# A change to a kernel

A Trainium2 kernel in raw Bass. Each change is traced through the code before it is run; then its result is given, and at the end why.

## The inputs

From the reference program:

~~~python
D_MODEL = 2048
BATCH = 1
SEQ = 512
DEPTH = 2
CHUNK = 64
Q_BLOCK = 2 * CHUNK
N_A = (DEPTH + 1) // 2
N_B = DEPTH - N_A
D_RNN = 5 * D_MODEL // 4
LRU_BLOCKS = 10
LRU_BW = D_RNN // LRU_BLOCKS
CONV_W = 4
LRU_C = 8.0
N_HEADS = 16
HEAD_DIM = 128
D_ATTN = N_HEADS * HEAD_DIM
EPS = 1e-6
kernel_name = "hawk_stickbreak_yoco_trunk"
_drawn_inputs = setup_inputs
def setup_inputs(seed: int = 0) -> dict:
    key = jax.random.key(seed)
    ks = jax.random.split(key, 20)
    def nrm(k, shape, scale):
        return jax.random.normal(k, shape, jnp.float32) * scale
    x = nrm(ks[0], (BATCH, SEQ, D_MODEL), 1.0)
    a_norm = 1.0 + nrm(ks[1], (N_A, D_MODEL), 0.01)
    a_w_in = nrm(ks[2], (N_A, D_MODEL, 2 * D_RNN), D_MODEL ** -0.5)
    a_conv_w = nrm(ks[3], (N_A, CONV_W, D_RNN), CONV_W ** -0.5)
    a_conv_b = nrm(ks[4], (N_A, D_RNN), 0.01)
    a_w_r = nrm(ks[5], (N_A, LRU_BLOCKS, LRU_BW, LRU_BW), LRU_BW ** -0.5)
    a_b_r = nrm(ks[6], (N_A, D_RNN), 0.01)
    a_w_i = nrm(ks[7], (N_A, LRU_BLOCKS, LRU_BW, LRU_BW), LRU_BW ** -0.5)
    a_b_i = nrm(ks[8], (N_A, D_RNN), 0.01)
    u = jax.random.uniform(ks[9], (N_A, D_RNN), jnp.float32, minval=0.9, maxval=0.999)
    a_root = u ** (1.0 / LRU_C)
    a_lambda = jnp.log(a_root) - jnp.log1p(-a_root)
    a_w_out = nrm(ks[10], (N_A, D_RNN, D_MODEL), D_RNN ** -0.5)
    kv_norm = 1.0 + nrm(ks[11], (D_MODEL,), 0.01)
    w_kv = nrm(ks[12], (D_MODEL, 2 * D_ATTN), D_MODEL ** -0.5)
    b_norm = 1.0 + nrm(ks[13], (N_B, D_MODEL), 0.01)
    b_w_in = nrm(ks[14], (N_B, D_MODEL, 2 * D_ATTN), D_MODEL ** -0.5)
    b_w_out = nrm(ks[15], (N_B, D_ATTN, D_MODEL), D_ATTN ** -0.5)
    final_norm = 1.0 + nrm(ks[16], (D_MODEL,), 0.01)
    return {
        "x": x, "a_norm": a_norm, "a_w_in": a_w_in, "a_conv_w": a_conv_w,
        "a_conv_b": a_conv_b, "a_w_r": a_w_r, "a_b_r": a_b_r, "a_w_i": a_w_i,
        "a_b_i": a_b_i, "a_lambda": a_lambda, "a_w_out": a_w_out,
        "kv_norm": kv_norm, "w_kv": w_kv, "b_norm": b_norm, "b_w_in": b_w_in,
        "b_w_out": b_w_out, "final_norm": final_norm,
    }
def setup_inputs(seed=0):
    import zlib
    import numpy as np
    out = dict(_drawn_inputs(seed))
    spreads = {}
    factors = {'a_norm': 8.0,
     'a_b_r': 8.0,
     'a_b_i': 8.0,
     'kv_norm': 8.0,
     'b_norm': 8.0,
     'final_norm': 5.808}
    for name, (base, spread) in spreads.items():
        noise = np.random.default_rng([zlib.crc32(name.encode()), seed]).standard_normal(out[name].shape)
        drawn = base * np.exp(spread * noise) if base else spread * noise
        out[name] = __import__('jax').numpy.asarray(drawn.astype(out[name].dtype))
    for name, factor in factors.items():
        out[name] = (out[name] * factor).astype(out[name].dtype)
    return out
~~~

## The kernel

This version passes the check below. Parts that the changes do not touch are left out, as marked.

~~~python
from contextlib import ExitStack
import concourse.bass as bass
from concourse import mybir
F32 = mybir.dt.float32
F32R = mybir.dt.float32r
ACT = mybir.ActivationFunctionType
ALU = mybir.AluOpType
AX = mybir.AxisListType
P = 128
S = 512
D = 2048
R = 2560
KD = D // P
KR = R // P
TT = S // P
HEADS = 16
PAIRS = HEADS // 2
BLOCKS = 10
EPS = 1e-6
LRU_C = 8.0
SCALE = float(P) ** -0.5
RING = 4
AHEAD = 12
LOOK = AHEAD - RING
TURN = 10
N1, N2, N3, N4 = 36, 20, 24, 64
B1, B2, B3 = BLOCKS // 2, KD // 4, PAIRS // 2
U1 = 0
U2 = U1 + N1 * B1
U3 = U2 + N2 * B2
U4 = U3 + N3 * PAIRS
UEND = U4 + N4
C_CONV, C_CB, C_BR, C_BI, C_LAM, C_GKV, C_GB, C_GA = 0, 80, 100, 120, 140, 160, 176, 192
NC = 208
# ... lines 35 to 47 left out
VG, VP = 2, KD // 2
NO = 7 * VP
VOPS = VG * NO
VRING, AHEAD_V = 6, 5
# ... lines 52 to 60 stand in the diff
        return g, o // 2, ("p1", "p6")[o % 2]
    if o < 4 * VP:
# ... lines 63 to 74 stand in the diff
    with ExitStack() as ctx:
        def sb(name, shape, dt=F32, scope=ctx):
            return scope.enter_context(nc.sbuf_tensor(name, shape, dt))
        def gap(name, size, scope=ctx):
            sb(name, [P, size // 4], F32, scope)
        def sem(name):
            return ctx.enter_context(nc.semaphore(name))
        ident = sb("ident", [P, P])
        ones = sb("ones", [P, P])
        cT = sb("cT", [P, NC])
# ... lines 85 to 88 left out
        diag = sb("diag", [P, TT, P])
# ... lines 90 to 92 left out
        gap("after_small", LINE_GAP)
        rb = sb("rb", [P, S])
        stage = sb("stage", [P, RING, 512])
        w_hi = sb("w_hi", [P, RING, 512], F32R)
        w_lo = sb("w_lo", [P, RING, 512], F32R)
        x_hi = sb("x_hi", [P, KD, S], F32R)
        x_lo = sb("x_lo", [P, KD, S], F32R)
# ... lines 100 to 106 stand in the diff
            xraw = sb("xraw", [P, TT, D], F32, mem0)
            rows_a = sb("rows_a", [P, P], F32, mem0)
            rows_b = sb("rows_b", [P, P], F32, mem0)
            rows_g = sb("rows_g", [P, P], F32, mem0)
        with ExitStack() as mem1:
# ... lines 112 to 119 left out
        with ExitStack() as mem12:
            gap("below_y", 38 * 1024, mem12)
            with ExitStack() as mem_y:
                y_hi = sb("y_hi", [P, KR, S], F32R, mem_y)
                y_lo = sb("y_lo", [P, KR, S], F32R, mem_y)
                with ExitStack() as mem2:
# ... lines 126 to 140 stand in the diff
            o_lo = sb("o_lo", [P, HEADS, S], F32R, mem34)
            x1_f = sb("x1_f", [P, 4, S], F32, mem34)
            with ExitStack() as mem3:
                q_hi = sb("q_hi", [P, 2, S], F32R, mem3)
# ... lines 145 to 170 left out
        w_used = sem("w_used")
# ... lines 172 to 213 left out
        sg_ready = sem("sg_ready")
        qk_f = sem("qk_f")
        qk_hi_ready = sem("qk_hi_ready")
        qk_lo_ready = sem("qk_lo_ready")
# ... lines 218 to 229 stand in the diff
        p6_taken = sem("p6_taken")
        u2_ready = sem("u2_ready")
        u3_ready = sem("u3_ready")
        c22_ready = sem("c22_ready")
# ... lines 234 to 262 left out
        def f(ap):
            return ap.bitcast(F32)
        def gain_column(phase, j):
            if phase == 1:
                return C_GA + 2 * (j % 18 % 8) if j % 18 < 16 else None
            if phase == 3:
                return (C_GKV if j // 8 % 3 == 1 else C_GB) + 2 * (j % 8)
# ... lines 270 to 272 left out
        def ahead(phase, n, last, q):
            u = q + AHEAD
            if u < n or not last:
                return phase, u % n, u
            return NEXT[phase], u - n, u
        def s_high(which, i):
# ... lines 279 to 290 stand in the diff
            return ((w_hi[:, slot, :], w_lo[:, slot, :]) if slot < RING else
# ... lines 292 to 297 stand in the diff
        def _(sp):
            def load(src, j, first, u):
                if not first:
                    sp.wait_ge(lo_ready, u - RING + 1)
                dst = stage[:, j % RING, :]
                if src.shape[0] == 2 * P:
                    dst = dst.rearrange("p (k c) -> p k c", k=2)
                    src = src.rearrange("(k p) c -> p k c", p=P)
                sp.dma_start(dst, src).then_inc(stage_full[j % RING], 16)
            def at(col, width=256):
                return bass.ds(col if isinstance(col, int) else sp.snap(col), width)
            def src1(n, j):
                j = j % 18
                if j >= 16:
                    w = a_w_r if j == 16 else a_w_i
                    return w[0, at(n, 1), :, :].rearrange("a r c -> (a r) c")
                return a_w_in[0, 256 * (j % 8):256 * (j % 8) + 256, at(n * 256 + (j // 8) * R)]
# ... lines 315 to 318 left out
            def rows_of(dst, first, src, signal):
                sp.dma_start(dst[first:first + src.shape[0], :], src).then_inc(signal, 16)
            def load_x(c):
                a, b = P * X_CHUNKS[c], P * X_CHUNKS[c + 1]
                sp.dma_start(xraw[:, :, a:b], x_v[:, :, a:b]).then_inc(x_in[c], 16)
# ... lines 324 to 327 left out
            load(src1(0, 0), 0, True, 0)
            load_x(0)
            for c in range(1, 4):
                load_x(c)
                load(src1(0, c), c, True, c)
            load_x(4)
            for dst, first, src in ((rows_a, 0, a_conv_w.rearrange("a k (t p) -> (a k t) p", p=P)),
                                    (rows_a, 80, by_tile(a_conv_b)), (rows_a, 100, by_tile(a_b_r)),
                                    (rows_b, 0, by_tile(a_b_i)), (rows_b, 20, by_tile(a_lambda)),
# ... lines 337 to 347 stand in the diff
                    load(a_w_out[0, rows:rows + 256, at(it * 512 + 256 * (j // 10))], j, False,
                         it * N2 + (U2 + j))
            V_STORES = ([(t, 0) for t in (0, 1)] + [(t, 1) for t in (2, 3)] + [(t, 0) for t in (2, 3)]
                        + [(t, 1) for t in (0, 1)])
            def v_store(g):
                for n, (t, h) in enumerate(V_STORES):
                    if n < 2:
                        sp.wait_ge(c11_taken, 2 * g + n + 1)
                    else:
# ... lines 357 to 400 stand in the diff
                if j == V_LOAD:
                    sp.wait_ge(v_stored, 16 * 8 * VG)
                    v_load(0)
            with sp.Fori(1, PAIRS) as it:
                for j in range(N3):
                    load(src3(it, j), j, False, it * N3 + (U3 + j))
                    if j == V_LOAD:
                        sp.wait_ge(pv_done, it * 2)
                        v_load(it)
            for j in range(N4):
                if j < U_HALF:
                    k, c = j % KD, j // KD
                    src = b_w_out[0, P * k:P * k + P, 512 * c:512 * c + 512]
                else:
                    k, c = 2 * (j % 8), 6 + (j - U_HALF) // 8
                    src = b_w_out[0, P * k:P * k + 2 * P, 256 * c:256 * c + 256]
                load(src, j, False, U4 + j)
                if j == 14:
                    sp.wait_ge(o_lo_ready, 1 + HEADS)
                    g_row = final_norm.rearrange("(a n) -> a n", a=1)
                    sp.dma_start(g_fin[:, :], g_row.to_broadcast([P, D])).then_inc(g_fin_in, 16)
            o_v = out.rearrange("b (t p) n -> (b t) p n", p=P)
            for t in range(TT):
                for half, scaled in ((1, scaled_b), (0, scaled_a)):
                    sp.wait_ge(scaled, t + 1)
                    c = D // 2 * half
                    sp.dma_start(o_v[t, :, c:c + D // 2], x2[:, t, c:c + D // 2]).then_inc(stored, 16)
            sp.wait_ge(stored, 16 * 2 * TT)
        @block.tensor
        def _(pe):
# ... lines 431 to 499 left out
            V_LEFT = {"p1": (x_hi, x_lo, 0, 0, (2, 3)), "p2": (x_hi, x_lo, 1, 0, (2, 3)),
                      "p4": (x_hi, x_lo, 1, 256, (4, 5))}
            V_SUM = {"p6": (S2, (0, 1)), "p7": (S3, (4, 5)), "p5": (S1, (6, 7)), "p3": (S4, (6, 7))}
# ... lines 503 to 537 left out
            def token_sums():
                pe.wait_ge(acc_step, 2 + KD)
                pe.wait_ge(p6_taken, 2)
                for t in range(TT):
                    mm = pe.matmul(ps[0][:, t:t + 1], acc[:, P * t:P * t + P], ones[:, 0:1],
                                   start=True, stop=True)
                mm.then_inc(stat_ready, 1)
# ... lines 545 to 654 left out
        def _(act):
            def split_hi(phase, j, slot):
                col = gain_column(phase, j)
# ... lines 658 to 660 left out
                nc.scalar.activation(w_hi[:, slot, 0:256], stage[:, slot, 0:256], ACT.Identity,
                                     scale=cT[:, col:col + 1])
                nc.scalar.activation(w_hi[:, slot, 256:512], stage[:, slot, 256:512], ACT.Identity,
                                     scale=cT[:, col + 1:col + 2]).then_inc(hi_ready, 1)
# ... lines 665 to 669 left out
            def hi_at(phase, n, base, it, last, q):
                ph, j, off = ahead(phase, n, last, q)
                slot = off % RING
                first = base + off - slot
# ... lines 674 to 700 left out
            def work1(it, pos):
# ... lines 702 to 711 left out
                if pos in range(18, 26) or pos in range(36, 44):
# ... lines 713 to 724 left out
                    if rel == 1:
                        for m in range(2):
                            act.wait_ge(ri_ready, it * 8 + (4 * b + m + 1))
                            nc.scalar.activation(tbuf[:, m, :], rbuf[:, m, :], ACT.Tanh,
                                                 scale=c_pos[:, bass.ds(t0 + m, 1)])
                        for m in range(2):
                            nc.scalar.activation(abuf[:, m, :], rbuf[:, m, :], ACT.Exp,
                                                 scale=c_neg[:, bass.ds(t0 + m, 1)]).then_inc(a_ready, 1)
# ... lines 733 to 748 left out
            with act.Fori(0, B1 - 1) as it:
                body1(it, False)
            body1(B1 - 1, True)
            def work2(it, pos):
                for b in range(2):
                    if pos == 10 * b + 11:
                        for m in range(2):
                            act.wait_ge(res_step, it * 8 + (4 * b + m + 3))
                            nc.scalar.copy(x_hi[:, bass.ds(it * 4 + (2 * b + m), 1), :],
                                           x1[:, m:m + 1, :]).then_inc(x1_hi_ready, 1)
# ... lines 759 to 803 stand in the diff
                act.wait_ge(s_step, 4 * VP)
                act.wait_ge(sq_ready, KD)
                for t in range(2):
                    nc.scalar.copy(u2[:, t, :], ps[t][:, :]).then_inc(p6_taken, 1)
            def take_c11(g):
                act.wait_ge(op_used, OPERAND[g, VP - 1, "p2"] + 1)
# ... lines 810 to 812 left out
                for t in range(2):
                    nc.scalar.activation(v_f[:, t, 0:512], ps[2 + t][:, :], ACT.Identity,
                                         scale=rs_tok[:, t:t + 1]).then_inc(c11_taken, 1)
            def scale(t, h):
                one = v_f[:, t, 512 * h:512 * h + 512]
                return nc.scalar.activation(one, one, ACT.Identity, scale=rs_tok[:, t:t + 1]).then_inc(v_taken, 1)
            def scale_c22(g):
                act.wait_ge(c11_taken, 2 * g + 2)
                act.wait_ge(c22_ready, 2 * g + 2)
                for t in (2, 3):
                    scale(t, 1)
            def scale_c21(g):
                for t in (2, 3):
                    act.wait_ge(c21_ready, 2 * g + t - 1)
                    scale(t, 0)
            def scale_c12(g):
                for t in (0, 1):
# ... lines 830 to 839 stand in the diff
                            sum_hi(which, i)
                if q == STAT_AT + AHEAD_V + 1:
                    act.wait_ge(sqrt_in, 2)
                    nc.scalar.activation(small[:, 1, :], small[:, 1, :], ACT.Sqrt).then_inc(sqrt_out, 1)
                g, o = divmod(q, NO)
                if o == 2 * VP + AHEAD_V - 1:
                    take_p6(g)
                if g:
                    if o == 3:
                        take_c11(g - 1)
                    if o == 5:
                        scale_c22(g - 1)
                    if o == 7:
                        scale_c21(g - 1)
                    if o == 9:
                        scale_c12(g - 1)
            def body2(it, last):
                for q in range(N2):
                    if not last or q + AHEAD < N2:
# ... lines 859 to 866 stand in the diff
                    if last and q == LOOK + 4:
                        value_step(4)
                    if last and q == LOOK + 5:
                        value_step(5)
                        value_step(6)
            with act.Fori(0, B2 - 1) as it:
                body2(it, False)
            body2(B2 - 1, True)
            for q in range(7, VOPS):
                value_step(q)
            for j in range(AHEAD):
                if j < RING:
                    act.wait_ge(op_used, VOPS - RING + j + 1)
# ... lines 880 to 888 left out
            def sticks(it, half, h, tiles):
                for i in tiles:
# ... lines 891 to 893 left out
                    nc.scalar.activation(keep[:, K_OFF[i]:K_OFF[i] + n], ps[bank][:, c:c + n], ACT.Sigmoid,
                                         scale=-SCALE).then_inc(sig_ready, 1)
                    nc.scalar.activation(wgt[:, W_OFF[i]:W_OFF[i] + n], ps[bank][:, c:c + n], ACT.Sigmoid,
                                         scale=SCALE).then_inc(sig_ready, 1)
# ... lines 898 to 960 left out
            for t in range(TT):
# ... lines 962 to 967 left out
                nc.scalar.activation(x2[:, t, 0:D // 2], x2[:, t, 0:D // 2], ACT.Identity,
                                     scale=rs_tok[:, t:t + 1]).then_inc(scaled_a, 1)
        @block.vector
        def _(dve):
# ... lines 972 to 976 left out
            def lo(phase, j, slot, u):
                dve.wait_ge(hi_ready, u + 1)
                col = gain_column(phase, j)
# ... lines 980 to 1002 left out
            def diagonals():
                for t in range(TT):
                    ins = nc.vector.tensor_scalar(diag[:, t, :], ident[:, :], rs_tok[:, t:t + 1], None, ALU.mult)
# ... lines 1006 to 1056 left out
            def work1(it, pos):
                for b in range(2):
# ... lines 1059 to 1065 left out
                    if rel in (9, 10):
                        for tap in (0, 1) if rel == 9 else (2, 3):
                            for m in range(2):
                                wc = cT[:, bass.ds(t0 + (C_CONV + KR * tap + m), 1)]
                                src = xbp[:, m, tap:tap + S]
                                if tap == 0:
                                    dve.wait_ge(xb_taken, t0 + (m + 1))
                                    ins = nc.vector.tensor_scalar(xc[:, m, :], src, wc,
                                                                  cT[:, bass.ds(t0 + (C_CB + m), 1)],
                                                                  ALU.mult, ALU.add)
                                else:
                                    dve.wait_ge(conv_step, it * 16 + (8 * b + 2 * tap - 1 + m))
                                    ins = nc.vector.scalar_tensor_tensor(xc[:, m, :], src, wc, xc[:, m, :],
                                                                         ALU.mult, ALU.add)
                                ins.then_inc(conv_step, 1)
# ... lines 1081 to 1090 left out
                    if rel == 20:
                        for m in range(2):
                            dve.wait_ge(a2_ready, t0 + (m + 1))
                            nc.vector.scalar_tensor_tensor(tbuf[:, m, :], rbuf[:, m, :], 1.0, tbuf[:, m, :],
                                                           ALU.add, ALU.mult).then_inc(expm1_ready, 1)
# ... lines 1096 to 1099 left out
                    if rel == 22:
# ... lines 1101 to 1105 left out
                        for m in range(2):
                            dve.wait_ge(u_ready, t0 + (m + 1))
                            nc.vector.tensor_tensor_scan(rbuf[:, m, :], abuf[:, m, :], tbuf[:, m, :], 0.0,
                                                         ALU.mult, ALU.add).then_inc(h_ready, 1)
                    if rel == 23:
                        for m in range(2):
# ... lines 1112 to 1120 stand in the diff
            with dve.Fori(0, B1 - 1) as it:
                body1(it, False)
            body1(B1 - 1, True)
            def work2(it, pos):
                for b in range(2):
                    if pos == 10 * b + 10:
                        dve.wait_ge(w_used, it * N2 + (U2 + 10 * b + 10))
                        dve.wait_ge(acc_step, it * 4 + (2 * b + 2))
                        for part in range(2):
                            for m in range(2):
                                tile = bass.ds(it * 4 + (2 * b + m), 1)
                                if part == 0:
                                    sums = ps[4 * b + m][:, :].rearrange("p (a n) -> p a n", a=1)
                                    ins = nc.vector.tensor_tensor(x1[:, m:m + 1, :], sums,
                                                                  f(x_hi[:, tile, :]), ALU.add)
                                else:
                                    dve.wait_ge(res_step, it * 8 + (4 * b + m + 1))
                                    ins = nc.vector.tensor_tensor(x1[:, m:m + 1, :], x1[:, m:m + 1, :],
                                                                  f(x_lo[:, tile, :]), ALU.add)
                                ins.then_inc(res_step, 1)
                    if pos == 10 * b + 12:
                        for m in range(2):
                            tile = bass.ds(it * 4 + (2 * b + m), 1)
# ... lines 1144 to 1185 stand in the diff
                nc.vector.tensor_tensor(s_lo[:, which, i, :], s_raw[:, which, i, :], f(s_high(which, i)),
                                        ALU.subtract).then_inc(s_lo_ready[which], 1)
            def make_u2(g):
                for t in range(2):
                    dve.wait_ge(p6_taken, 2 * g + t + 1)
                    nc.vector.tensor_tensor(u2[:, t, :], u2[:, t, :], ps[2 + t][:, :],
                                            ALU.add).then_inc(u2_ready, 1)
            def make_u3(g):
                dve.wait_ge(op_used, OPERAND[g, VP - 1, "p7"] + 1)
                if g:
                    dve.wait_ge(v_stored, 16 * 8 * g)
                for t in range(2):
                    dve.wait_ge(u2_ready, 2 * g + t + 1)
                    nc.vector.tensor_tensor(v_f[:, 2 + t, 512:1024], u2[:, t, :], ps[4 + t][:, :],
                                            ALU.add).then_inc(u3_ready, 1)
            def make_c22(g):
                dve.wait_ge(op_used, OPERAND[g, VP - 1, "p5"] + 1)
                for t in range(2):
                    dve.wait_ge(u3_ready, 2 * g + t + 1)
                    nc.vector.tensor_tensor(v_f[:, 2 + t, 512:1024], v_f[:, 2 + t, 512:1024], ps[6 + t][:, :],
                                            ALU.subtract).then_inc(c22_ready, 1)
            def make_c21(g):
                dve.wait_ge(op_used, OPERAND[g, VP - 1, "p4"] + 1)
                for t in range(2):
                    nc.vector.tensor_tensor(v_f[:, 2 + t, 0:512], u2[:, t, :], ps[4 + t][:, :],
                                            ALU.add).then_inc(c21_ready, 1)
            def make_c12(g):
                dve.wait_ge(op_used, OPERAND[g, VP - 1, "p3"] + 1)
                for t in range(2):
# ... lines 1215 to 1227 stand in the diff
                if o == 4 * VP + AHEAD_V - 1:
                    make_u3(g)
                if o == 4 * VP + AHEAD_V:
                    make_c22(g)
                if g and o == AHEAD_V - 1:
                    make_c21(g - 1)
                if g and o == AHEAD_V:
                    make_c12(g - 1)
                if q == STAT_AT + AHEAD_V + 1:
                    dve.wait_ge(stat_ready, 1)
                    rsqrt(ps[0][:, 0:TT], small[:, 0, :], small[:, 1, :], small[:, 2, :], rs_tok[:, :], 2)
                    diagonals()
                if q == SPREAD_AT + AHEAD_V + 2:
                    take_rb(2, ps[1])
            def body2(it, last):
                for q in range(N2):
                    if not last or q + AHEAD < N2:
# ... lines 1245 to 1252 stand in the diff
                    if last and q == LOOK + 4:
                        value_step(4)
                    if last and q == LOOK + 5:
                        value_step(5)
                        value_step(6)
            with dve.Fori(0, B2 - 1) as it:
                body2(it, False)
            body2(B2 - 1, True)
            for q in range(7, VOPS):
                value_step(q)
# ... lines 1263 to 1370 left out
        def _(pool):
# ... lines 1372 to 1378 left out
            with pool.Fori(0, BLOCKS) as n:
                for m in range(2):
                    pool.wait_ge(xc_hi_ready, n * 2 + (m + 1))
                    nc.gpsimd.tensor_tensor(xc_lo[:, m, :], xc[:, m, :], f(xc_hi[:, m, :]),
                                            ALU.subtract).then_inc(xc_lo_ready, 1)
# ... lines 1384 to 1386 left out
                for m in range(2):
                    pool.wait_ge(y_hi_ready, n * 2 + (m + 1))
                    nc.gpsimd.tensor_tensor(y_lo[:, bass.ds(n * 2 + m, 1), :], gate[:, m:m + 1, :],
                                            f(y_hi[:, bass.ds(n * 2 + m, 1), :]),
                                            ALU.subtract).then_inc(y_lo_ready, 1)
            for half in range(2):
                nc.gpsimd.memset(acc[:, 256 * half:256 * half + 256], 0.0).then_inc(acc_step, 1)
            def token_sums(n):
                one = n if isinstance(n, int) else bass.ds(n, 1)
                x_even, x_odd = x1[:, 0, :], x1[:, 1, :]
                if not isinstance(n, int):
                    x_even, x_odd = x1[:, 0:1, :], x1[:, 1:2, :]
                half = (lambda a, h: a[:, 256 * h:256 * h + 256]) if isinstance(n, int) else (
                    lambda a, h: a[:, :, 256 * h:256 * h + 256])
                one_sum = lambda which: s_raw[:, which, one, :]
                for nth, (which, lhs, rhs, op) in enumerate(((S1, half(x_even, 1), half(x_odd, 1), ALU.add),
                                                             (S3, half(x_even, 1), half(x_even, 0), ALU.subtract),
                                                             (S2, one_sum(S1), half(x_even, 0), ALU.subtract),
                                                             (S4, one_sum(S2), half(x_odd, 0), ALU.subtract))):
                    if which == S1:
                        pool.wait_ge(res_step, n * 4 + 4)
                    if which in (S2, S4):
                        pool.wait_ge(s_step, n * 4 + nth)
                    nc.gpsimd.tensor_tensor(one_sum(which), lhs, rhs, op).then_inc(s_step, 1)
            def squares(n):
                for m in range(2):
# ... lines 1413 to 1459 stand in the diff
                return nc.gpsimd.affine_select(out=block, in_=block, compare_op=ALU.is_gt, fill=fill, base=0,
                                               pattern=[[-1, P]], channel_multiplier=1)
            def x1_parts(c):
                if c:
                    pool.wait_ge(x1_f_used, c)
                for n in range(4):
                    nc.gpsimd.tensor_tensor(x1_f[:, n, :], f(x_hi[:, 4 * c + n, :]), f(x_lo[:, 4 * c + n, :]),
                                            ALU.add).then_inc(x1_f_ready, 1)
# ... lines 1468 to 1475 left out
            with pool.Fori(0, PAIRS) as p:
                for dst, src, c in ((q_lo, q_hi, 0), (k_lo, k_hi, 2)):
                    for m in range(2):
                        pool.wait_ge(qk_hi_ready, p * 4 + (c + m + 1))
                        nc.gpsimd.tensor_tensor(dst[:, m, :], kf[:, m, :], f(src[:, m, :]),
                                                ALU.subtract).then_inc(qk_lo_ready, 1)
# ... lines 1482 to 1486 left out
                for h in range(2):
                    pool.wait_ge(o_hi_ready, p * 2 + (h + 1))
                    nc.gpsimd.tensor_tensor(o_lo[:, bass.ds(p * 2 + h, 1), :], kf[:, h:h + 1, :],
                                            f(o_hi[:, bass.ds(p * 2 + h, 1), :]),
                                            ALU.subtract).then_inc(o_lo_ready, 1)
# ... lines 1492 to 1511 left out
~~~

## The check

Each version is built for the chip and then run in the instruction-level simulator with its race detector on. The run must end, and the outputs must be finite and agree with the reference within bounds. A version can fail by a data race, a semaphore race, a deadlock, NaN or inf, wrong values, a read of memory that it has not written, or a refusal by the build. The simulator fills memory that was never written with NaN and refuses most reads of bytes that still belong to an earlier tile. The race detector takes semaphore waits and drains, with what follows from them, as order. Queue order serves between TensorE's matmuls and transposes, except in the row-tile case below; on another engine it does not order a compute instruction's write after an earlier compute instruction's read, whatever the distance. It also counts as data races, when nothing orders them, two engines on one PSUM bank and 32-partition quadrant, reads included; two matmuls from different row tiles of one tiling mode into one bank and quadrant; and two Pool instructions in which different Q7 cores both read or both write the same 16 partitions, the cores being counted from each operand's start partition. A wait on an engine's compute instruction covers its earlier compute instructions. Most reads of SBUF or PSUM bytes last written under another tensor's name are refused, padding included.

## Change 1, to the kernel above

~~~diff
--- before.py
+++ after.py
@@ -52,9 +52,11 @@
 S1, S2, S3, S4 = range(4)
 STAT_AT, SPREAD_AT = 42, 48
 S2_HI_AT = {2: 4, 3: 5, 4: 7, 5: 9, 6: 11, 7: 13}
-S3_HI_AT = {0: 6, 1: 8, 2: 10, 3: 12, 4: 14, 5: 16, 6: 17, 7: 18}
+S3_HI_AT = {i: 8 + 2 * i for i in range(VP)}
 S1_HI_AT = {i: 13 + 2 * i for i in range(VP)}
 S4_HI_AT = {i: 30 + 3 * i for i in range(VP)}
+T1, T2, T3, T4 = range(4)
+T_IN, T_SUM, T_OUT = 16, 3, 24
 def operand(q):
     g, o = divmod(q, NO)
     if o < 2 * VP:
@@ -63,12 +65,6 @@
         return g, o // 2 - VP, ("p7", "p5")[o % 2]
     return g, (o - 4 * VP) // 3, ("p2", "p4", "p3")[(o - 4 * VP) % 3]
 OPERAND = {operand(q): q for q in range(VOPS)}
-V_LOADS = [(g, sweep, i, block) for g in range(VG)
-           for sweep, blocks in (("a", ("b11", "b12", "b22")), ("b", ("b11", "b12")), ("y", ("b21", "b22")))
-           for i in range(VP) for block in blocks]
-V_SLOT = [0, 1, 2, 3, 1, 2, 0] + [(4, 5, 6, 3, 1, 2, 0)[n % 7] for n in range(len(V_LOADS) - 7)]
-V_AT = {key: n for n, key in enumerate(V_LOADS)}
-V_FULL = [16 * V_SLOT[:n + 1].count(V_SLOT[n]) for n in range(len(V_LOADS))]
 LOG1P_TERMS = (1 / 17, 1 / 15, 1 / 13, 1 / 11, 1 / 9, 1 / 7, 1 / 5, 1 / 3)
 def build(nc, x, a_norm, a_w_in, a_conv_w, a_conv_b, a_w_r, a_b_r, a_w_i, a_b_i, a_lambda, a_w_out,
           kv_norm, w_kv, b_norm, b_w_in, b_w_out, final_norm, out):
@@ -100,7 +96,6 @@
         with ExitStack() as mem_s:
             s_lo = sb("s_lo", [P, 4, VP, 256], F32R, mem_s)
             s2_hi = sb("s2_hi", [P, 2, 256], F32R, mem_s)
-            t1 = sb("t1", [P, 2, 512], F32, mem_s)
         with ExitStack() as mem_r:
             s_raw = sb("s_raw", [P, 4, VP, 256], F32, mem_r)
         with ExitStack() as mem0:
@@ -126,15 +121,15 @@
                     x1 = sb("x1", [P, 2, S], F32, mem2)
                     sq = sb("sq", [P, 2, S], F32, mem2)
                     acc = sb("acc", [P, S], F32, mem2)
+            with ExitStack() as mem_b:
+                gap("below_b_raw", 2 * (2 * KR - 4) * 1024, mem_b)
+                b_raw = sb("b_raw", [P, 4, 512], F32, mem_b)
             with ExitStack() as mem_v:
                 v_f = sb("v_f", [P, TT, 1024], F32, mem_v)
-                t2 = sb("t2", [P, VP, 512], F32, mem_v)
                 s_hi = sb("s_hi", [P, 4 * VP - 2, 256], F32R, mem_v)
-                t3 = sb("t3", [P, 512], F32, mem_v)
-                b22g = sb("b22g", [P, 512], F32, mem_v)
                 v_whi = sb("v_whi", [P, VRING - RING, 512], F32R, mem_v)
                 v_wlo = sb("v_wlo", [P, VRING - RING, 512], F32R, mem_v)
-                v_stage = sb("v_stage", [P, 3, 512], F32, mem_v)
+                v_stage = sb("v_stage", [P, VRING - RING, 512], F32, mem_v)
         u2 = x1
         with ExitStack() as mem34:
             o_hi = sb("o_hi", [P, HEADS, S], F32R, mem34)
@@ -218,12 +213,10 @@
         s_step = sem("s_step")
         s_hi_ready = [sem(f"s{n + 1}_hi_ready") for n in range(4)]
         s_lo_ready = [sem(f"s{n + 1}_lo_ready") for n in range(4)]
-        v_full = [sem(f"v_full{n}") for n in range(7)]
-        t1_ready = sem("t1_ready")
-        b22g_ready = sem("b22g_ready")
-        t2_ready = sem("t2_ready")
-        t3_ready = sem("t3_ready")
-        t4_ready = sem("t4_ready")
+        b_in = sem("b_in")
+        t_made = sem("t_made")
+        t_out = sem("t_out")
+        op_full = [sem(f"op_full{n}") for n in range(VRING)]
         op_hi = sem("op_hi")
         op_lo = sem("op_lo")
         op_used = sem("op_used")
@@ -279,12 +272,8 @@
             if which == S2:
                 return s2_hi[:, i, :] if i < 2 else s_hi[:, i - 2, :]
             return s_hi[:, VP - 2 + VP * (S1, S3, S4).index(which) + i, :]
-        def t2_at(g, i):
-            return rb[:, :] if g == 0 and i == 0 else t2[:, i, :]
-        def b22g_at(g, i):
-            return diag[:, :, :].rearrange("p t n -> p (t n)") if g == 0 and i < 2 else b22g[:, :]
-        def v_block(g, sweep, i, block):
-            slot = V_SLOT[V_AT[g, sweep, i, block]]
+        def v_staged(q):
+            slot = q % VRING
             return stage[:, slot, :] if slot < RING else v_stage[:, slot - RING, :]
         def v_weights(q):
             slot = q % VRING
@@ -292,6 +281,7 @@
                     (v_whi[:, slot - RING, :], v_wlo[:, slot - RING, :]))
         def kv_gain(k):
             return cT[:, C_GKV + k:C_GKV + k + 1]
+        t_scratch = nc.dram_tensor("t_scratch", (4, VP * P, VG * 512), F32).ap()
         v_scratch = nc.dram_tensor("v_scratch", (S, D), F32).ap().rearrange("(t p) n -> p t n", p=P)
         block = ctx.enter_context(nc.Block())
         @block.sync
@@ -337,11 +327,36 @@
                                     (rows_b, C_GKV - C_BI, kv_norm.rearrange("(t p) -> t p", p=P)),
                                     (rows_b, C_GB - C_BI, by_tile(b_norm))):
                 rows_of(dst, first, src, rows_in)
+            def blocks_in(it, c):
+                if not isinstance(it, int) or 4 * it + c:
+                    sp.wait_ge(t_out, it * 256 + 64 * c)
+                rows = w_kv.rearrange("(n r) c -> n r c", r=4 * P)
+                for n, (odd, half) in enumerate(((0, 0), (0, 1), (1, 1), (1, 0))):
+                    row, col = P * (2 * (c // 2) + odd), D + 1024 * (c % 2) + 512 * half
+                    src = rows[at(it, 1), row:row + P, col:col + 512].rearrange("n r c -> (n r) c")
+                    sp.dma_start(b_raw[:, n, :], src).then_inc(b_in, 16)
+            def sums_out(it, c):
+                sp.wait_ge(t_made, it * 20 + (5 * c + 5))
+                for n, which in ((1, T1), (2, T2), (0, T3), (3, T4)):
+                    dst = t_scratch[which].rearrange("(n r) c -> n r c", r=2 * P)
+                    dst = dst[at(it, 1), P * (c // 2):P * (c // 2) + P, 512 * (c % 2):512 * (c % 2) + 512]
+                    sp.dma_start(dst.rearrange("n r c -> (n r) c"), b_raw[:, n, :]).then_inc(t_out, 16)
+            def block_sums(it, j, first=False, last=False):
+                for c in range(4):
+                    for at_j, step in ((T_OUT, sums_out), (T_IN, blocks_in)):
+                        n, e = divmod(9 * c + at_j, N1)
+                        if e == j and not (first and n) and not (last and not n):
+                            step(it - n if isinstance(it, int) or n == 0 else sp.snap(it - n), c)
             for j in range(RING, N1):
                 load(src1(j // 18, j), j, False, U1 + j)
-            with sp.Fori(1, B1) as it:
+                block_sums(0, j, first=True)
+            with sp.Fori(1, B1 - 1) as it:
                 for j in range(N1):
                     load(src1(it * 2 + j // 18, j), j, False, it * N1 + (U1 + j))
+                    block_sums(it, j)
+            for j in range(N1):
+                load(src1((B1 - 1) * 2 + j // 18, j), j, False, (B1 - 1) * N1 + (U1 + j))
+                block_sums(B1 - 1, j, last=True)
             with sp.Fori(0, B2) as it:
                 for j in range(N2):
                     rows = 256 * (j % 10)
@@ -357,44 +372,34 @@
                         sp.wait_ge(v_taken, 6 * g + n - 1)
                     sp.dma_start(v_scratch[:, t, 1024 * g + 512 * h:1024 * g + 512 * h + 512],
                                  v_f[:, t, 512 * h:512 * h + 512]).then_inc(v_stored, 16)
-            def block_read(n):
-                g, sweep, i, block = V_LOADS[n]
-                m = 2 * VP * g + (VP if sweep == "b" else 0) + i
-                if block == "b12" or block == "b11":
-                    sp.wait_ge(t1_ready, m + 1)
-                if sweep == "a" and block == "b11":
-                    sp.wait_ge(op_lo, OPERAND[g, i, "p1"] + 1)
-                if sweep == "b" and block == "b11":
-                    sp.wait_ge(t3_ready, VP * g + i + 1)
-                if sweep == "a" and block == "b22":
-                    sp.wait_ge(b22g_ready, VP * g + i + 1)
-                if block == "b21":
-                    sp.wait_ge(op_lo, OPERAND[g, i, "p2"] + 1)
-                    sp.wait_ge(t4_ready, VP * g + i + 1)
-                if sweep == "y" and block == "b22":
-                    sp.wait_ge(op_lo, OPERAND[g, i, "p3"] + 1)
-            def block_load(n):
-                slot = V_SLOT[n]
-                before = [e for e in range(n) if V_SLOT[e] == slot]
-                if before:
-                    block_read(before[-1])
+            def operand_load(q):
+                g, i, name = operand(q)
+                slot = q % VRING
+                if q >= VRING:
+                    sp.wait_ge(op_lo, q - VRING + 1)
                 elif slot < RING:
                     sp.wait_ge(lo_ready, U3 - RING + slot + 1)
                 else:
                     sp.wait_ge(w_used, U3)
-                g, sweep, i, block = V_LOADS[n]
-                row = P * (2 * i + (block in ("b21", "b22")))
-                col = D + 1024 * g + 512 * (block in ("b12", "b22"))
-                sp.dma_start(v_block(g, sweep, i, block), w_kv[row:row + P, col:col + 512]).then_inc(v_full[slot], 16)
+                if q == 0:
+                    sp.wait_ge(t_out, 16 * 4 * VP * VG)
+                if name in ("p1", "p2", "p3"):
+                    odd, half = {"p1": (0, 0), "p2": (1, 0), "p3": (1, 1)}[name]
+                    row, col = P * (2 * i + odd), D + 1024 * g + 512 * half
+                    src = w_kv[row:row + P, col:col + 512]
+                else:
+                    src = t_scratch[{"p5": T1, "p6": T2, "p7": T3, "p4": T4}[name]]
+                    src = src[P * i:P * i + P, 512 * g:512 * g + 512]
+                sp.dma_start(v_staged(q), src).then_inc(op_full[slot], 16)
             def v_load(p):
                 sp.dma_start(f(v_lo[:, :, :]), v_scratch[:, :, at(p * (2 * P), 2 * P)]).then_inc(v_in, 16)
-            for n in range(len(V_LOADS)):
-                block_load(n)
-                if n == len(V_LOADS) // 2 + 3 * VP:
+            for q in range(VOPS):
+                operand_load(q)
+                if q == NO + 2 * VP:
                     v_store(0)
             for j in range(N3):
                 if j < RING:
-                    block_read(max(n for n in range(len(V_LOADS)) if V_SLOT[n] == j))
+                    sp.wait_ge(op_lo, VOPS - RING + j + 1)
                 load(src3(0, j), j, False, U3 + j)
                 if j == V_STORE:
                     v_store(1)
@@ -759,45 +764,24 @@
                         for m in range(2):
                             act.wait_ge(acc_step, it * 4 + (2 * b + m + 1))
                             nc.scalar.activation(sq[:, m, :], x1[:, m, :], ACT.Square).then_inc(sq_ready, 1)
-            def block22(q):
-                g, i, name = operand(q)
-                n = V_AT[g, "a", i, "b22"]
-                act.wait_ge(v_full[V_SLOT[n]], V_FULL[n])
-                if VP * g + i:
-                    act.wait_ge(t2_ready, VP * g + i)
-                nc.scalar.activation(b22g_at(g, i), v_block(g, "a", i, "b22"), ACT.Identity,
-                                     scale=kv_gain(2 * i + 1)).then_inc(b22g_ready, 1)
             def operand_hi(q):
                 g, i, name = operand(q)
                 dst = v_weights(q)[0]
+                act.wait_ge(op_full[q % VRING], 16 * (q // VRING + 1))
                 if q < RING:
                     act.wait_ge(w_used, U3 - RING + q + 1)
                 elif q < VRING:
                     act.wait_ge(w_used, U3)
                 else:
                     act.wait_ge(op_used, q - VRING + 1)
-                if name in ("p1", "p2", "p3"):
-                    sweep, block, odd = {"p1": ("a", "b11", 0), "p2": ("y", "b21", 1), "p3": ("y", "b22", 1)}[name]
-                    n = V_AT[g, sweep, i, block]
-                    act.wait_ge(v_full[V_SLOT[n]], V_FULL[n])
-                    ins = nc.scalar.activation(dst, v_block(g, sweep, i, block), ACT.Identity,
-                                               scale=kv_gain(2 * i + odd))
-                elif name == "p5":
-                    m = 2 * VP * g + VP + i
-                    act.wait_ge(t1_ready, m + 1)
-                    ins = nc.scalar.activation(dst, t1[:, m % 2, :], ACT.Identity, scale=kv_gain(2 * i))
-                elif name == "p6":
-                    act.wait_ge(t2_ready, VP * g + i + 1)
-                    ins = nc.scalar.activation(dst, t2_at(g, i), ACT.Copy)
-                elif name == "p7":
-                    act.wait_ge(t3_ready, VP * g + i + 1)
-                    ins = nc.scalar.activation(dst, t3[:, :], ACT.Copy)
+                if name in ("p1", "p2", "p3", "p5"):
+                    odd = name in ("p2", "p3")
+                    ins = nc.scalar.activation(dst, v_staged(q), ACT.Identity, scale=kv_gain(2 * i + odd))
                 else:
-                    act.wait_ge(t4_ready, VP * g + i + 1)
-                    ins = nc.scalar.activation(dst, t2_at(g, i), ACT.Copy)
+                    ins = nc.scalar.activation(dst, v_staged(q), ACT.Copy)
                 ins.then_inc(op_hi, 1)
             def sum_hi(which, i):
-                act.wait_ge(s_step, 4 * i + {S1: 1, S3: 2, S2: 3, S4: 4}[which])
+                act.wait_ge(s_step, 4 * i + 4)
                 nc.scalar.copy(s_high(which, i), s_raw[:, which, i, :]).then_inc(s_hi_ready[which], 1)
             def take_p6(g):
                 act.wait_ge(op_used, NO * g + 2 * VP)
@@ -830,10 +814,7 @@
                     act.wait_ge(c12_ready, 2 * g + t + 1)
                     scale(t, 1)
             def value_step(q):
-                if q + 2 < VOPS and operand(q + 2)[2] == "p6":
-                    block22(q + 2)
-                if q >= 0:
-                    operand_hi(q)
+                operand_hi(q)
                 for which, at in ((S2, S2_HI_AT), (S3, S3_HI_AT), (S1, S1_HI_AT), (S4, S4_HI_AT)):
                     for i, step in at.items():
                         if step == q:
@@ -859,8 +840,6 @@
                         hi_at(2, N2, U2, it, last, q)
                     if last and q in (2, 3):
                         sum_hi(S2, q - 2)
-                    if last and q == LOOK:
-                        value_step(-1)
                     if last and LOOK <= q < LOOK + 4:
                         value_step(q - LOOK)
                     work2(it, q + LOOK)
@@ -1112,9 +1091,26 @@
                             dve.wait_ge(h_ready, t0 + (m + 1))
                             nc.vector.tensor_tensor(gate[:, m, :], rbuf[:, m, :], gate[:, m, :],
                                                     ALU.mult).then_inc(y_ready, 1)
+            def block_sum(it, c, n):
+                even = cT[:, bass.ds(it * 4 + (C_GKV + 2 * (c // 2)), 1)]
+                odd = cT[:, bass.ds(it * 4 + (C_GKV + 2 * (c // 2) + 1), 1)]
+                b11, b12, b22, b21 = (b_raw[:, e, :] for e in range(4))
+                if n == 0:
+                    dve.wait_ge(b_in, it * 256 + (64 * c + 64))
+                    ins = nc.vector.tensor_tensor(b12, b11, b12, ALU.subtract)
+                elif n == 1:
+                    ins = nc.vector.tensor_scalar(b22, b22, odd, None, ALU.mult)
+                else:
+                    dve.wait_ge(t_made, it * 20 + (5 * c + n))
+                    out, left, gain, op, right = ((b22, b12, even, ALU.add, b22), (b11, b11, even, ALU.subtract, b22),
+                                                  (b21, b21, odd, ALU.subtract, b22))[n - 2]
+                    ins = nc.vector.scalar_tensor_tensor(out, left, gain, right, ALU.mult, op)
+                ins.then_inc(t_made, 1)
             def body1(it, last):
                 for q in range(N1):
                     lo_at(1, N1, U1, it, last, q)
+                    if not last and T_SUM <= q % 9 < T_SUM + 5:
+                        block_sum(it, q // 9, q % 9 - T_SUM)
                     work1(it, q + LOOK)
             take_rb(1, ps[4])
             dve.wait_ge(y_lo_ready, 1)
@@ -1144,42 +1140,16 @@
                             dve.wait_ge(x1_hi_ready, it * 4 + (2 * b + m + 1))
                             nc.vector.tensor_tensor(x_lo[:, tile, :], x1[:, m:m + 1, :], f(x_hi[:, tile, :]),
                                                     ALU.subtract).then_inc(x1_lo_ready, 1)
-            def block_sum(q):
-                g, i, name = operand(q)
-                n = VP * g + i
-                if name == "p6":
-                    dve.wait_ge(t1_ready, 2 * VP * g + i + 1)
-                    dve.wait_ge(b22g_ready, n + 1)
-                    if g == 0 and i == 1:
-                        dve.wait_ge(w_used, U3)
-                    nc.vector.scalar_tensor_tensor(t2_at(g, i), t1[:, i % 2, :], kv_gain(2 * i), b22g_at(g, i),
-                                                   ALU.mult, ALU.add).then_inc(t2_ready, 1)
-                elif name == "p7":
-                    at = V_AT[g, "b", i, "b11"]
-                    dve.wait_ge(v_full[V_SLOT[at]], V_FULL[at])
-                    if n:
-                        dve.wait_ge(op_lo, OPERAND[(n - 1) // VP, (n - 1) % VP, "p7"] + 1)
-                    nc.vector.scalar_tensor_tensor(t3[:, :], v_block(g, "b", i, "b11"), kv_gain(2 * i), t2_at(g, i),
-                                                   ALU.mult, ALU.subtract).then_inc(t3_ready, 1)
-                elif name == "p4":
-                    at = V_AT[g, "y", i, "b21"]
-                    dve.wait_ge(v_full[V_SLOT[at]], V_FULL[at])
-                    nc.vector.scalar_tensor_tensor(t2_at(g, i), v_block(g, "y", i, "b21"), kv_gain(2 * i + 1),
-                                                   t2_at(g, i), ALU.mult, ALU.subtract).then_inc(t4_ready, 1)
             def operand_lo(q):
                 g, i, name = operand(q)
                 hi_w, lo_w = v_weights(q)
                 dve.wait_ge(op_hi, q + 1)
-                if name in ("p1", "p2", "p3"):
-                    sweep, block, odd = {"p1": ("a", "b11", 0), "p2": ("y", "b21", 1), "p3": ("y", "b22", 1)}[name]
-                    ins = nc.vector.scalar_tensor_tensor(lo_w, v_block(g, sweep, i, block), kv_gain(2 * i + odd),
-                                                         f(hi_w), ALU.mult, ALU.subtract)
-                elif name == "p5":
-                    ins = nc.vector.scalar_tensor_tensor(lo_w, t1[:, (2 * VP * g + VP + i) % 2, :], kv_gain(2 * i),
-                                                         f(hi_w), ALU.mult, ALU.subtract)
+                if name in ("p1", "p2", "p3", "p5"):
+                    odd = name in ("p2", "p3")
+                    ins = nc.vector.scalar_tensor_tensor(lo_w, v_staged(q), kv_gain(2 * i + odd), f(hi_w),
+                                                         ALU.mult, ALU.subtract)
                 else:
-                    src = t3[:, :] if name == "p7" else t2_at(g, i)
-                    ins = nc.vector.tensor_tensor(lo_w, src, f(hi_w), ALU.subtract)
+                    ins = nc.vector.tensor_tensor(lo_w, v_staged(q), f(hi_w), ALU.subtract)
                 ins.then_inc(op_lo, 1)
             def sum_lo(which, i):
                 dve.wait_ge(s_hi_ready[which], i + 1)
@@ -1215,13 +1185,11 @@
                     nc.vector.tensor_tensor(v_f[:, t, 512:1024], u2[:, t, :], ps[6 + t][:, :],
                                             ALU.subtract).then_inc(c12_ready, 1)
             def value_step(q):
-                if q + 1 < VOPS:
-                    block_sum(q + 1)
-                if q >= 0:
-                    operand_lo(q)
-                for i, step in S2_HI_AT.items():
-                    if step == q and i < 4:
-                        sum_lo(S2, i)
+                operand_lo(q)
+                for which, at in ((S2, S2_HI_AT), (S3, S3_HI_AT), (S1, S1_HI_AT), (S4, S4_HI_AT)):
+                    for i, step in at.items():
+                        if step == q:
+                            sum_lo(which, i)
                 g, o = divmod(q, NO)
                 if o == 2 * VP + AHEAD_V:
                     make_u2(g)
@@ -1245,8 +1213,6 @@
                         lo_at(2, N2, U2, it, last, q)
                     if last and q in (3, 4):
                         sum_lo(S2, q - 3)
-                    if last and q == LOOK:
-                        value_step(-1)
                     if last and LOOK <= q < LOOK + 4:
                         value_step(q - LOOK)
                     work2(it, q + LOOK)
@@ -1413,47 +1379,11 @@
                     pool.wait_ge(sq_ready, n * 2 + (m + 1))
                     pool.wait_ge(acc_step, n * 2 + (m + 2))
                     nc.gpsimd.tensor_tensor(acc[:, :], acc[:, :], sq[:, m, :], ALU.add).then_inc(acc_step, 1)
-            def first_block(g, sweep, i):
-                m = 2 * VP * g + (VP if sweep == "b" else 0) + i
-                for block in ("b11", "b12"):
-                    n = V_AT[g, sweep, i, block]
-                    pool.wait_ge(v_full[V_SLOT[n]], V_FULL[n])
-                if m >= 2:
-                    h, e = divmod(m - 2, 2 * VP)
-                    if e < VP:
-                        pool.wait_ge(t2_ready, VP * h + e + 1)
-                    else:
-                        pool.wait_ge(op_lo, OPERAND[h, e - VP, "p5"] + 1)
-                nc.gpsimd.tensor_tensor(t1[:, m % 2, :], v_block(g, sweep, i, "b11"), v_block(g, sweep, i, "b12"),
-                                        ALU.subtract).then_inc(t1_ready, 1)
-            def sum_lo(which, i):
-                pool.wait_ge(s_hi_ready[which], i + 1)
-                nc.gpsimd.tensor_tensor(s_lo[:, which, i, :], s_raw[:, which, i, :], f(s_high(which, i)),
-                                        ALU.subtract).then_inc(s_lo_ready[which], 1)
             with pool.Fori(0, VP - 1) as n:
                 token_sums(n)
                 squares(n)
-            for i in range(VP):
-                first_block(0, "a", i)
-                if i == 3:
-                    token_sums(VP - 1)
-                if i >= 4:
-                    sum_lo(S2, i)
-                    sum_lo(S3, i - 4)
-            for i in range(VP):
-                first_block(0, "b", i)
-                sum_lo(S1, i)
-                if i < 4:
-                    sum_lo(S3, i + 4)
-            sum_lo(S4, 0)
-            sum_lo(S4, 1)
+            token_sums(VP - 1)
             squares(VP - 1)
-            for i in range(2, VP):
-                sum_lo(S4, i)
-            for g in range(1, VG):
-                for sweep in ("a", "b"):
-                    for i in range(VP):
-                        first_block(g, sweep, i)
             pool.wait_ge(op_used, VOPS)
             pool.wait_ge(c12_ready, 2 * VG)
             def below_diagonal(block, fill):
~~~

### Trace

1. Hunks in order.
 - Constants: `S3_HI_AT` becomes 8+2i; `T1..T4`, `T_IN, T_SUM, T_OUT = 16, 3, 24` are added; the V_LOADS tables go.
 - Buffers: `t1`, `t2`, `t3`, `b22g` go; `v_stage` shrinks to 2 slots; `b_raw` (8 KiB) appears above a gap in the `mem12` scope; `s_hi`, `v_whi`, `v_wlo` and `v_stage` move down.
 - Semaphores: `b_in`, `t_made`, `t_out`, `op_full[6]` replace `v_full`, `t1_ready` and the rest.
 - DRAM: `t_scratch` (4, 1024, 1024).
 - SP: `blocks_in`, `sums_out`, `block_sums` inside phase 1; `operand_load` instead of `block_load`.
 - ACT: `block22` removed, `operand_hi` reads `v_staged(q)`, `sum_hi` waits for 4i+4.
 - DVE: `block_sum` in phase 1, simpler `operand_lo`, all later `sum_lo`.
 - Pool: `first_block` and `sum_lo` removed.

2. Arithmetic of the new sums. Loads put b11, b12, b22, b21 in parts 0 to 3. DVE: b12 = b11-b12 (T1); b22 = b22*odd; b22 = b12*even+b22 (T2); b11 = b11*even-b22 (T3); b21 = b21*odd-b22 (T4). The output list `(1, T1), (2, T2), (0, T3), (3, T4)` matches. The gain columns `it * 4 + (C_GKV + 2 * (c // 2))` match row tile 4it+2(c//2). The scratch row is 256it+128(c//2) = 128i, as `src[P * i:P * i + P, ...]` reads it. The values close. n=0 waits for the loads, and steps 2 to 4 wait for `t_made` to reach base+n, so same-engine reads after writes are covered.

3. Counts. Each group gives `b_in` 64, `t_made` 5, `t_out` 64; per `it` that is 256, 20, 256. Group (0,0) waits `b_in` 64; (1,2) waits 256+192=448; (3,3) waits 768+256=1024. `sums_out(3,3)` waits `t_made` 60+20=80, the total. `blocks_in(3,3)` waits `t_out` 960, exactly the fifteen earlier groups. No later group can fill an earlier count, because each input group waits for all earlier outputs. The counts close.

4. Can SP and DVE block each other? Input c is issued after load 9c+16, which needs the lo of 9c+12, that is DVE q=9c. DVE wants it at q=9c+3. Output comes after load 9c+24, which needs DVE q=9c+8, past the last sum at q=9c+7. For c=3, 43 = 36+7 and 51 = 36+15, so these fall in the next body with `it - n`. In the final body only `n=1` steps remain: `sums_out(3,2)` at j=6, `blocks_in(3,3)` at j=7, `sums_out(3,3)` at j=15. DVE sums run in bodies 0 to 3. No cycle.

5. Where is `b_raw`? `y_hi` takes 20*2048 = 40 KiB and `y_lo` the next 40 KiB, from the end of `below_y`. The gap is 2*(40-4)*1024 = 72 KiB from that same base, so `b_raw` spans 72 to 80 KiB. That is exactly `y_lo` tiles 16 to 19. Who writes those, and when? Pool writes `y_lo[:, bass.ds(n * 2 + m, 1), :]` for n=8 and 9, in the last phase-1 body. Are all `b_raw` accesses finished by then?

6. The DVE and input sides: Pool waits for `y_hi_ready` 17, which follows DVE's gate product in body 4. DVE ran its last `block_sum` in body 3, and its `b_in` wait covered the last input DMA. Those accesses are ordered. Outputs up to (3,2) were waited for in `blocks_in(3,3)`, whose DMA DVE then waited for. Ordered too.

7. The last output, `sums_out(3,3)`: four DMAs read `b_raw[:, n, :]` and increment `t_out` to 1024. The lines that wait on `t_out` are `blocks_in` (highest value 960) and `operand_load` at q=0, `sp.wait_ge(t_out, 16 * 4 * VP * VG)` = 1024. The latter stands after all phase-2 loads on SP. Pool's y_lo writes do not depend on it. The left-out Pool lines are untouched, and `t_out` did not exist before, so no wait can hide there.

8. Could later stage loads give the order? SP issues load 160 and onward behind `sums_out(3,3)`, and DVE's y product for n=8 needs some of those. Their completion shows only that the four stores were issued. The Trainium skill's DMA page says that completion is not FIFO per issuing engine, and that only the completion semaphore's full count shows a DMA is finished. The stores therefore may still be reading part 0 when Pool writes `y_lo` tile 16, at the same address. The wait chain from `t_out` 1024 to Pool's write is missing. This is a write after a DMA read with nothing to order it.

9. Value-phase memory. `s_hi` now starts 16 KiB into y, on `y_hi` tile 8. Its first write is `sum_hi(S2, 2)` in `value_step(4)`, after `operand_hi(4)` waited `w_used` U3, so PE's y reads are over. `v_stage` slots 4 and 5 wait for U3 as well. `s_raw` and `s_lo` share addresses, hence an in-place subtraction; `sum_hi` now waits for 4i+4, so Pool's reads of S1 and S2 are over before `sum_lo`. Closed.

10. Ring and order. Load q waits `op_lo` q-5, freeing slot q%6; `op_full` waits 16*(q//6+1). VOPS=112: q=108 to 111 use slots 0 to 3, matching `VOPS - RING + j + 1`. S3 for i is ready at 8+2i, before p7 at 16+2i; S4 at 30+3i, before p3 at 34+3i. `v_store(0)` at q=72 needs the ACT step at 65, whose loads are issued. Closed.

11. `cT` columns at C_GKV are now read in body 0, q=4; the lines that fill them are left out, so that is undecided. Merging a size-1 leading dimension over a partial row slice also depends on builder behaviour not printed.

12. Weighing: sums, counts, ring and buffer moves hold. The one fault the printed lines establish is the last output group's read of `b_raw` against Pool's write of `y_lo` tiles 16 to 19, which no wait orders. It lacks an order whatever the timing, so the race detector should report it in the last phase-1 body.

Verdict before the run: it fails with a data race (chance of passing: 14 in 100).

### Result

The version passed the check. It also gave the right result on a Trainium2 chip.

## Why change 1 passed

A near version failed with a data race:

~~~text
RaceCondition: Single-core race (core 0)
WRITE(s_lo) without proper synchronization with prior op READ(s_raw) which is Pool instruction #127, but this WRITE is only synchronized with Pool instructions through #126.
Prior Instruction I-11666 :  PL TensorTensor wait:S[s_step]>=31 out=[dt.float32@s_raw_set+7936:[[8192, 128], [1, 256]]] in=[dt.float32@s_raw_set+3840:[[8192, 128], [1, 256]], dt.float32@x1_set+512:[[1024, 128], [1, 256]]] op=AluOpType.subtract  update:S[s_step]++1
[cut]
~~~

From that version to this one:

~~~diff
--- before.py
+++ after.py
@@ -782,5 +782,5 @@
                 ins.then_inc(op_hi, 1)
             def sum_hi(which, i):
-                act.wait_ge(s_step, 4 * i + {S1: 1, S3: 2, S2: 3, S4: 4}[which])
+                act.wait_ge(s_step, 4 * i + 4)
                 nc.scalar.copy(s_high(which, i), s_raw[:, which, i, :]).then_inc(s_hi_ready[which], 1)
             def take_p6(g):
~~~

The nearest break is `sum_lo(S2, 7)`, now always run by DVE. It writes `s_lo` over the bytes of `s_raw`. Pool's last sum, S4, still reads S2 there: the message's input offset 3840 is 15*256, S2 with i=7, and its output offset 7936 is 31*256, S4 with i=7. That instruction itself needs `s_step` 31.

The near version's `sum_hi` also waited for only 4*7+3=31 before S2, so ACT and then DVE could go on beside the read. `act.wait_ge(s_step, 4 * i + 4)` asks for 32, which is the S4 instruction's own increment. `s_hi_ready` carries that to DVE. The deciding rule is the message's: a write must be synchronised with the earlier read.

The other tight place is `b_raw` on `y_lo` tiles 16 to 19. `sums_out(3,3)` is issued after load 15 of the last body, just before loads 16 and 17, the gate weights of block 8. The `y` of block 8 needs those gates. An order through these later loads of the same queue is likely the detector's reason. On the chip, the Trainium skill's DMA page says each increment lands only after that SDMA engine's earlier writes. Stores and loads both span 128 partitions, so k=16 and all engines are covered.

The trace in hindsight. Step 8 went wrong. It found that the `y` of block 8 needs loads behind `sums_out(3,3)`, then dismissed this: "Their completion shows only that the four stores were issued." It took the DMA page's warning without its condition. The page's example is a later k=1 DMA after a k=16 one; its strongly ordered increment covers earlier writes on each engine used.

The printed shapes, `b_raw[:, n, :]` and the 128-partition `stage` slots, give k=16 on both sides. `T_OUT = 24` puts the group at 51 = 36+15, just before the `a_w_r` load at 16.

Step 7's "no wait can hide there" considered only waits on `t_out`, not an indirect order through `stage_full`. Step 12 inherits the error. Step 9 did close the `s_raw`/`s_lo` risk with the right line.

To carry over. When a buffer overlays memory written later, look for an order through later DMAs of the same queue, and compare their engine counts k before calling it missing. When an in-place write moves to another engine, make its wait cover the last reader, not only the producer.
